# Hybrid layer: bidirectional gated linear attention, sliding-window attention and squared-ReLU MLP

A Trainium2 kernel in Tile, and a series of changes to it. Each change is traced through the code, then its result is given.

The kernel normalises and transposes eight row tiles of x into high and low F32R halves (`uth`, `utl`), and every projection listed in `seq` is 24 matmuls per half that add the products hi·hi, lo·hi and hi·lo in one PSUM bank. The weights of these projections go through a queue in the order of `seq`, with two "wh" and two "wl" slots. Sixteen sliding-window units and four GLA heads leave their results in the DRAM tiles `otd[n]`; `wout(n)` multiplies them by w_out, adds the residual and fills `zth` and `ztl` for the MLP, which runs `up` and `down` over 16 groups of 256 hidden columns. Large SBUF areas (U0 to U3, G0 to G3, S0 to S3) are single-buffered tags that one phase hands to the next. Semaphores follow from the recorded reads and writes of each tile, DRAM tiles included.

## The inputs

The reference program's inputs, by name, type and shape:

~~~text
x: float32 [1, 1024, 1024]
norm_mix_pre: float32 [1, 1024]
w_in: float32 [1, 1024, 2336]
w_gate_up_fwd: float32 [1, 16, 256]
b_gate_fwd: float32 [1, 256]
w_gate_up_bwd: float32 [1, 16, 256]
b_gate_bwd: float32 [1, 256]
gla_norm: float32 [1, 128]
swa_sink: float32 [1, 8]
rel_bias: float32 [32, 8]
w_out: float32 [1, 1024, 1024]
norm_mix_post: float32 [1, 1024]
norm_mlp_pre: float32 [1, 1024]
w_up: float32 [1, 1024, 4096]
w_down: float32 [1, 4096, 1024]
norm_mlp_post: float32 [1, 1024]
~~~

## The kernel

This version passes the check below.

~~~python
import math
from contextlib import ExitStack
import numpy as np
import concourse.bass as bass
from concourse import mybir
F32 = mybir.dt.float32
F32R = mybir.dt.float32r
I32 = mybir.dt.int32
AF = mybir.ActivationFunctionType
ALU = mybir.AluOpType
D = 1024
S = 1024
NT = 8
FF = 4096
EPS = 1e-6
BIG = 1e30
C_Q, C_K, C_V, C_GA, C_Z, C_QS, C_KS, C_VS = 0, 256, 512, 1024, 1536, 1568, 2080, 2208
KB = 256
class Stop(Exception):
    pass
def hybrid_layer(tc, x, g_mix_pre, w_in, w_gu_f, b_g_f, w_gu_b, b_g_b, gla_norm, sink, rel_bias, w_out,
                 g_mix_post, g_mlp_pre, w_up, w_down, g_mlp_post, onehot, relmask, out):
    nc = tc.nc
    with ExitStack() as ctx:
        sb = ctx.enter_context(tc.tile_pool(name="sb", bufs=1))
        ps = ctx.enter_context(tc.tile_pool(name="ps", bufs=1, space=bass.MemoryType.PSUM))
        dr = ctx.enter_context(tc.tile_pool(name="dr", bufs=1, space=bass.MemoryType.DRAM))
        BUFS = {"mm": 2, "ga": 2, "tr": 2, "lg": 2}
        def bank(tag, name="bk"):
            return ps.tile([128, 512], F32, tag=tag, bufs=BUFS[tag], name=name)
        def slot(tag, kb, dt, name, bufs=1):
            t = sb.tile([128, int(kb * KB)], dt, tag=tag, bufs=bufs, name=name)
            def cut(off, n, *shape):
                ap = t[:, int(round(off * KB)):int(round(off * KB)) + n]
                if len(shape) == 2:
                    ap = ap.rearrange("p (a b) -> p a b", a=shape[0])
                return ap
            def cut3(off, a, b):
                return cut(off, a * b, a, b)
            cut.three = cut3
            return cut
        cst = slot("cst", 3.25, F32, "cst")
        ident = cst(0, 128)
        wdiag = cst(0.5, 128)
        mask_t = sb.tile([128, 128], I32, name="mask_lt")
        mask_lt = mask_t[:, :]
        so = [1.0]
        def small(n):
            ap = cst(so[0], n)
            so[0] += n / KB
            assert so[0] <= 3.25
            return ap
        gnh = small(1)
        sgn = small(2)
        mhalf = small(8)
        nsink = small(8)
        dsc = small(32).rearrange("p (h n) -> p h n", h=4)
        rings = {}
        def tiny_ring(name, n, w):
            rings[name] = [[small(w) for _ in range(n)], 0]
        tiny_ring("misc", 16, 8)
        tiny_ring("gla", 8, 4)
        tiny_ring("swa", 16, 4)
        def tiny(n=8, ring="misc"):
            r = rings[ring]
            r[1] += 1
            return r[0][r[1] % len(r[0])][:, 0:n]
        nc.scalar.preload_act_table_set("natural_log_exp_and_others")
        nc.gpsimd.memset(ident, 1.0)
        nc.gpsimd.affine_select(out=ident, in_=ident, pattern=[[1, 128]], base=0, channel_multiplier=-1,
                                compare_op=ALU.is_equal, fill=0.0)
        nc.vector.memset(mhalf, -0.5)
        nc.vector.memset(sgn[0:64, 0:1], 1.0 / 16)
        nc.vector.memset(sgn[64:128, 0:1], -1.0 / 16)
        nc.vector.memset(sgn[0:64, 1:2], -1.0 / 16)
        nc.vector.memset(sgn[64:128, 1:2], 1.0 / 16)
        def transpose4(dst_bank, srcs):
            for i, s in enumerate(srcs):
                nc.tensor.transpose(dst_bank[:, i * 128:(i + 1) * 128], s, ident)
        def rstd_of(ss, n=1):
            r = tiny(n)
            nc.gpsimd.tensor_scalar(r, ss, EPS, None, op0=ALU.add)
            nc.gpsimd.tensor_tensor(out=r, in0=r, in1=mhalf[:, 0:n], op=ALU.pow)
            return r
        def raw_tile():
            return slot("raw", 4, F32, "raw", 2)
        w_in_r = w_in[0].rearrange("(kt p) c -> p kt c", p=128)
        def split(raw, hi, lo):
            nc.scalar.copy(hi, raw)
            nc.vector.tensor_sub(lo, raw, hi)
        class Win:
            def fetch(self, cols):
                raw = raw_tile().three(0, 8, 128)
                w = 0
                for c0, n in cols:
                    nc.sync.dma_start(raw[:, :, w:w + n], w_in_r[:, :, c0:c0 + n])
                    w += n
                hi = slot("wh", 4, F32R, "wh", 2).three(0, 8, 128)
                lo = slot("wl", 4, F32R, "wl", 2).three(0, 8, 128)
                split(raw, hi, lo)
                return hi, lo
        uth = [None, None]
        utl = [None, None]
        for hf in range(2):
            uth[hf] = slot(f"U{2 * hf}", 16, F32R, "uth").three(0, 8, 512)
            utl[hf] = slot(f"U{2 * hf + 1}", 16, F32R, "utl").three(0, 8, 512)
        def dense_half(w, half):
            hi, lo = w
            p = bank("mm", "pin")
            n = 0
            for a, b in ((hi, uth[half]), (lo, uth[half]), (hi, utl[half])):
                for kt in range(8):
                    nc.tensor.matmul(p, lhsT=a[:, kt, :], rhs=b[:, kt, :], start=n == 0, stop=n == 23)
                    n += 1
            return p
        e0 = slot("G0", 16, F32, "e0")
        e1 = slot("G1", 16, F32, "e1")
        e2 = slot("G2", 20, F32, "e2")
        e3 = slot("G3", 8, F32R, "e3")
        e4 = slot("S3", 2, F32R, "e4")
        e5 = slot("S0", 16, F32, "e5")
        s2 = slot("S2", 18, F32, "s2")
        win = Win()
        seq = [("ks", [(C_KS, 128)]), ("vs", [(C_VS, 128)])]
        seq += [(f"qs{i}", [(C_QS + 64 * i, 64), (C_QS + 64 * (i + 4), 64)]) for i in range(4)]
        for hp in range(2):
            seq += [(f"k{hp}", [(C_K + 128 * hp, 128)]), (f"q{hp}", [(C_Q + 128 * hp, 128)])]
            seq += [(f"v{h}", [(C_V + 128 * h, 128)]) for h in (2 * hp, 2 * hp + 1)]
        seq += [(f"ga{h}", [(C_GA + 128 * h, 128)]) for h in range(4)]
        queue = []
        nxt = [0]
        def fetch_next():
            if nxt[0] < len(seq):
                queue.append((seq[nxt[0]][0], win.fetch(seq[nxt[0]][1])))
                nxt[0] += 1
        def dense(name):
            nm, w = queue.pop(0)
            assert nm == name, (nm, name)
            r = [dense_half(w, 0), dense_half(w, 1)]
            fetch_next()
            return r
        gb = e0(12, 1024)
        xts = [e0(4 * t, 1024) for t in range(3)] + [e5(4 * t, 1024) for t in range(4)]
        xt = []
        def load_x(t):
            xt.append(xts[t % 7])
            nc.sync.dma_start(xt[t], x[0, t * 128:(t + 1) * 128, :])
        load_x(0)
        nc.sync.dma_start(gb, g_mix_pre.broadcast_to([128, 1024]))
        load_x(1)
        zraw = raw_tile().three(0, 8, 32)
        nc.sync.dma_start(zraw, w_in_r[:, :, C_Z:C_Z + 32])
        zw = e4.three(0, 8, 64)
        nc.scalar.copy(zw[:, :, 0:32], zraw)
        nc.vector.tensor_sub(zw[:, :, 32:64], zraw, zw[:, :, 0:32])
        load_x(2)
        load_x(3)
        for t in range(NT):
            xn = e1(4 * (t % 2), 1024)
            ss = tiny(1)
            nc.scalar.activation(xn, xt[t], AF.Square, scale=1.0 / 32, accum_out=ss)
            r = rstd_of(ss)
            nc.vector.scalar_tensor_tensor(out=xn, in0=xt[t], scalar=r, in1=gb, op0=ALU.mult, op1=ALU.mult)
            for k4 in range(2):
                p = bank("tr", "pxt")
                transpose4(p, [xn[:, (k4 * 4 + j) * 128:(k4 * 4 + j + 1) * 128] for j in range(4)])
                p3 = p.rearrange("p (a b) -> p a b", a=4)
                h_ = uth[t // 4][:, k4 * 4:k4 * 4 + 4, (t % 4) * 128:(t % 4 + 1) * 128]
                l_ = utl[t // 4][:, k4 * 4:k4 * 4 + 4, (t % 4) * 128:(t % 4 + 1) * 128]
                nc.scalar.copy(h_, p3)
                nc.vector.tensor_sub(l_, p3, h_)
            if t == 0:
                for k in range(4, 7):
                    load_x(k)
                fetch_next()
                load_x(7)
            if t == 2:
                fetch_next()
        nc.gpsimd.memset(wdiag, 1.0)
        nc.gpsimd.affine_select(out=wdiag, in_=wdiag, pattern=[[1, 128]], base=0, channel_multiplier=-1,
                                compare_op=ALU.not_equal, fill=2.0)
        nc.gpsimd.memset(mask_lt, 1)
        nc.gpsimd.affine_select(out=mask_lt, in_=mask_lt, pattern=[[1, 128]], base=0, channel_multiplier=-1,
                                compare_op=ALU.is_gt, fill=0)
        nc.gpsimd.memset(dsc, 0.0)
        nc.sync.dma_start(gnh, gla_norm.rearrange("a p -> p a"))
        sk = tiny(8)
        nc.sync.dma_start(sk, sink.broadcast_to([128, 8]))
        nc.vector.tensor_scalar(nsink, sk, -1.0, None, op0=ALU.mult)
        bias = s2.three(0, 8, 384)
        oh = s2(12, 512)[0:32]
        rb = s2(14, 8)[0:32]
        rm = e2(16, 512)[0:8]
        brow = s2(15, 512)[0:8]
        nc.sync.dma_start(oh, onehot)
        nc.sync.dma_start(rb, rel_bias)
        nc.sync.dma_start(rm, relmask.broadcast_to([8, 512]))
        pb = bank("lg", "pb")
        nc.tensor.matmul(pb[0:8, :], lhsT=rb, rhs=oh, start=True, stop=True)
        nc.vector.scalar_tensor_tensor(out=brow, in0=pb[0:8, :], scalar=-1.0, in1=rm, op0=ALU.mult, op1=ALU.add)
        bscr = dr.tile([8, 128 * 512], F32, name="bscr")
        nc.sync.dma_start(bscr.rearrange("h (c j) -> h c j", c=128), brow[:, None, :].broadcast_to([8, 128, 512]))
        for h in range(8):
            src = bscr[h, 127:127 + 511 * 128].rearrange("(c j) -> c j", j=511)[:, 0:384]
            nc.sync.dma_start(bias[:, h, :], src)
        graw = e2.three(14, 4, 128)
        gw = e3.three(4, 4, 128)
        glo = e3.three(6, 4, 128)
        nc.gpsimd.memset(graw[0:96], 0.0)
        for r0 in (0, 32, 64):
            nc.sync.dma_start(graw[r0:r0 + 16, :, 0:64], w_gu_f[0].rearrange("p (h d) -> p h d", h=4))
            nc.sync.dma_start(graw[r0 + 16:r0 + 32, :, 64:128], w_gu_b[0].rearrange("p (h d) -> p h d", h=4))
        nc.sync.dma_start(graw[96:97, :, 0:64], b_g_f.rearrange("a (h d) -> a h d", h=4))
        nc.sync.dma_start(graw[96:97, :, 64:128], b_g_b.rearrange("a (h d) -> a h d", h=4))
        nc.scalar.copy(gw[0:97], graw[0:97])
        nc.vector.tensor_sub(glo[64:97], graw[64:97], gw[64:97])
        nc.scalar.copy(gw[64:96], glo[64:96])
        nc.gpsimd.dma_start(gw[97:98], glo[96:97].bitcast(F32))
        s0 = slot("S0", 16, F32R, "s0")
        s1 = slot("S1", 20, F32R, "s1")
        kkh = [s0(0, 1024), s0(4, 1024)]
        kkl = s0(8, 1024)
        vs = s1(0, 2048).rearrange("p (b k d) -> p b k d", b=8, k=2)
        def evac_ks(half):
            sl = slice(half * 512, half * 512 + 512)
            p = pk[half]
            for kv in range(2):
                for r0 in (64 * kv, 64 - 64 * kv):
                    nc.scalar.copy(kkh[kv][r0:r0 + 64, sl], p[64 * kv:64 * kv + 64, :])
                r0 = 64 * kv
                nc.vector.tensor_sub(kkl[r0:r0 + 64, sl], p[r0:r0 + 64, :], kkh[kv][r0:r0 + 64, sl])
        def evac_vs(half):
            t = e2(16 + 2 * half, 512)
            nc.scalar.copy(t, pv[half])
            p = bank("tr", "pvt")
            transpose4(p, [t[:, j * 128:(j + 1) * 128] for j in range(4)])
            p4 = p.rearrange("p (b k d) -> p b k d", b=4, k=2)
            for kv in range(2):
                hi = vs[:, half * 4:half * 4 + 4, kv, 0:64]
                nc.scalar.copy(hi, p4[:, :, kv, :])
                nc.vector.tensor_sub(vs[:, half * 4:half * 4 + 4, kv, 64:128], p4[:, :, kv, :], hi)
        zf = e1(8, 1024)[0:32]
        zst = e3(0, 1024)
        one = tiny(1)
        ones = e1(8, 1024)[96:98]
        nc.vector.memset(ones, 1.0)
        nc.scalar.copy(zst[96:98], ones)
        def z_half(half):
            sl = slice(half * 512, half * 512 + 512)
            p = bank("mm", "pz")
            for kt in range(8):
                nc.tensor.matmul(p[0:64, :], lhsT=zw[:, kt, :], rhs=uth[half][:, kt, :], start=kt == 0, stop=kt == 7)
                if kt < 7:
                    nc.tensor.matmul(p[0:32, :], lhsT=zw[:, kt, 0:32], rhs=utl[half][:, kt, :], start=False, stop=False)
                if kt == 0:
                    nc.tensor.matmul(p[0:32, :], lhsT=zw[:, 7, 0:32], rhs=utl[half][:, 7, :], start=False, stop=False)
            nc.scalar.copy(zf[:, sl], p[32:64, :])
            nc.vector.tensor_add(zf[:, sl], p[0:32, :], zf[:, sl])
            nc.scalar.copy(zst[0:32, sl], zf[:, sl])
            nc.vector.tensor_sub(zst[32:64, sl], zf[:, sl], zst[0:32, sl])
            nc.scalar.copy(zst[64:96, sl], zf[:, sl])
        wks, wvs = queue.pop(0)[1], queue.pop(0)[1]
        pk, pv = [None, None], [None, None]
        for half in range(2):
            z_half(half)
            pk[half] = dense_half(wks, half)
            if half:
                fetch_next()
            pv[half] = dense_half(wvs, half)
            evac_ks(half)
            evac_vs(half)
        fetch_next()
        scm = e2(12.5, 264)
        scm3 = scm.rearrange("p (c j) -> p c j", j=66)
        nc.vector.memset(scm, 1.0)
        nc.vector.memset(scm3[:, :, 0:1], 0.0)
        LA2 = e2(4, 1056)
        LA = LA2.rearrange("p (c j) -> p c j", j=66)
        W2 = e2(8.25, 1056)
        W = W2.rearrange("p (c j) -> p c j", j=66)
        nc.gpsimd.memset(LA2, 0.0)
        xd = [dr.tile([128, 1024], F32, name=f"xd{h}") for h in range(4)]
        for h in range(4):
            L = e2(16 * (h % 2), 1024)
            gs = []
            for half in range(2):
                g = bank("ga", "pg")
                nc.tensor.matmul(g, lhsT=gw[0:98, h, :], rhs=zst[0:98, half * 512:half * 512 + 512],
                                 start=True, stop=True)
                nc.scalar.activation(L[:, half * 512:half * 512 + 512], g, AF.Abs)
                gs.append(g)
            nc.scalar.activation(L, L, AF.Exp, scale=-1.0)
            nc.scalar.activation(L, L, AF.Ln, bias=1.0)
            L3 = L.rearrange("p (c j) -> p c j", j=64)
            for half in range(2):
                g3 = gs[half].rearrange("p (c j) -> p c j", j=64)
                cs = slice(half * 8, half * 8 + 8)
                for r0, o0 in ((0, 1), (64, 2)):
                    nc.vector.scalar_tensor_tensor(out=LA[r0:r0 + 64, cs, o0:o0 + 64], in0=g3[r0:r0 + 64],
                                                   scalar=0.0, in1=L3[r0:r0 + 64, cs, :],
                                                   op0=ALU.min, op1=ALU.subtract)
            for c in range(4):
                nc.vector.tensor_tensor_scan(W2[:, c * 264:c * 264 + 264], scm, LA2[:, c * 264:c * 264 + 264],
                                             0.0, ALU.mult, ALU.add)
            X4 = L.rearrange("p (n e j) -> p n e j", e=2, j=64)
            W4 = W2.rearrange("p (n e j) -> p n e j", e=2, j=66)
            nc.vector.tensor_sub(X4[:, :, 0, :], W4[:, :, 0, 1:65], W4[:, :, 0, 65:66].broadcast_to([128, 8, 64]))
            nc.scalar.copy(X4[:, :, 1, :], W4[:, :, 1, 1:65])
            dd = tiny(7)
            nc.vector.tensor_add(dd, W4[:, 0:7, 1, 65], W4[:, 1:8, 0, 65])
            nc.scalar.activation(dsc[0:64, h, 0:7], dd[0:64], AF.Exp, scale=1.0 / 16)
            nc.scalar.activation(dsc[64:128, h, 1:8], dd[64:128], AF.Exp, scale=1.0 / 16)
            nc.sync.dma_start(xd[h], L)
        g3 = slot("G3", 8, F32, "g3")
        g1 = slot("G1", 16, F32, "g1")
        st_i = [0]
        def stage():
            st_i[0] += 1
            return g1(4 + 2 * (st_i[0] % 2), 512)
        qsd = [[dr.tile([128, 4, 512], F32, name=f"qsd{kv}{hf}") for hf in range(2)] for kv in range(2)]
        for i in range(4):
            pq = dense(f"qs{i}")
            for half in range(2):
                for kv in range(2):
                    st = stage().bitcast(F32R)
                    a, b = 64 * kv, 64 - 64 * kv
                    nc.scalar.mul(st[a:a + 64], pq[half][a:a + 64, :], -0.125)
                    nc.vector.scalar_tensor_tensor(out=st[b:b + 64], in0=pq[half][a:a + 64, :], scalar=-0.125,
                                                   in1=st[a:a + 64], op0=ALU.mult, op1=ALU.subtract)
                    nc.sync.dma_start(qsd[kv][half][:, i, :], st.bitcast(F32))
        otd = [dr.tile([8, 128, 128], F32, name=f"otd{n}") for n in range(8)]
        s3 = slot("S3", 2, F32, "s3")
        QSR = [s0.three(12, 4, 128), s0.three(14, 4, 128)]
        PR = [s2(12 + 1.5 * i, 384) for i in range(4)]
        PTH = s1(8, 1536).rearrange("p (j c) -> p j c", j=3)
        PTL = s1(14, 1536).rearrange("p (j c) -> p j c", j=3)
        OS = s3(0, 512)
        class Unit:
            def __init__(self, n, kv):
                self.n, self.kv = n, kv
                self.kb0 = max(n - 1, 0)
                self.nk = min(n + 1, 7) - self.kb0 + 1
                self.off = (self.kb0 - (n - 1)) * 128
                self.r0 = 64 * kv
            def load(self):
                n = self.n
                self.qs = QSR[self.kv]
                nc.gpsimd.dma_start(self.qs, qsd[self.kv][n // 4][:, :, (n % 4) * 128:(n % 4) * 128 + 128])
                self.mn, self.e4, self.dn, self.rd = [tiny(4, "swa") for _ in range(4)]
            def logits(self, i):
                kv, a, w = self.kv, self.r0, self.nk * 128
                h = kv * 4 + i
                ks = slice(self.kb0 * 128, self.kb0 * 128 + w)
                pl = bank("lg", "pl")
                nc.tensor.matmul(pl[:, 0:w], lhsT=self.qs[:, i, :], rhs=kkh[kv][:, ks], start=True, stop=False)
                nc.tensor.matmul(pl[:, 0:w], lhsT=self.qs[a:a + 64, i, :], rhs=kkl[a:a + 64, ks],
                                 start=False, stop=True)
                p_ = PR[i][:, 0:w]
                nc.vector.tensor_tensor_reduce(out=p_, in0=pl[:, 0:w], in1=bias[:, h, self.off:self.off + w],
                                               scale=1.0, scalar=nsink[:, h:h + 1], op0=ALU.add, op1=ALU.min,
                                               accum_out=self.mn[:, i:i + 1])
                nc.scalar.activation(p_, p_, AF.Exp, scale=-1.0, bias=self.mn[:, i:i + 1],
                                     accum_out=self.dn[:, i:i + 1])
            def norm(self):
                nsk = nsink[:, self.kv * 4:self.kv * 4 + 4]
                nc.vector.tensor_sub(self.e4, self.mn, nsk)
                nc.scalar.activation(self.e4, self.e4, AF.Exp)
                nc.vector.tensor_add(self.dn, self.dn, self.e4)
                nc.vector.reciprocal(self.rd, self.dn)
                for i in range(4):
                    p_ = PR[i][:, 0:self.nk * 128]
                    nc.vector.tensor_scalar(p_, p_, self.rd[:, i:i + 1], None, op0=ALU.mult)
            def trans(self, i):
                nk = self.nk
                pt = bank("tr", "ppt")
                transpose4(pt, [PR[i][:, j * 128:(j + 1) * 128] for j in range(nk)])
                p3 = pt[:, 0:nk * 128].rearrange("p (j c) -> p j c", j=nk)
                th, tl = [t[:, 0:nk, i * 128:(i + 1) * 128] for t in (PTH, PTL)]
                nc.scalar.copy(th, p3)
                nc.vector.tensor_sub(tl, p3, th)
            def pv(self):
                nk, kv, a = self.nk, self.kv, self.r0
                po = bank("lg", "pvo")
                for j in range(nk):
                    vb = vs[:, self.kb0 + j, kv, :]
                    if j < nk - 1:
                        nc.tensor.matmul(po, lhsT=vb, rhs=PTH[:, j, :], start=j == 0, stop=False)
                        nc.tensor.matmul(po[0:64, :], lhsT=vb[:, 0:64], rhs=PTL[:, j, :], start=False, stop=False)
                    else:
                        nc.tensor.matmul(po[0:64, :], lhsT=vb[:, 0:64], rhs=PTL[:, j, :], start=False, stop=False)
                        nc.tensor.matmul(po, lhsT=vb, rhs=PTH[:, j, :], start=False, stop=True)
                osl = OS[a:a + 64, :]
                nc.scalar.copy(osl, po[64:128, :])
                nc.vector.tensor_add(osl, po[0:64, :], osl)
                nc.sync.dma_start(otd[self.n][4:8, a:a + 64, :].rearrange("i p c -> p i c"),
                                  osl.rearrange("p (i c) -> p i c", i=4))
        units = [Unit(n, kv) for n in range(8) for kv in range(2)]
        uidx = [0]
        def swa_step():
            u = uidx[0]
            uidx[0] += 1
            if u == 0:
                units[0].load()
                for i in range(4):
                    units[0].logits(i)
                units[0].norm()
            if u + 1 < 16:
                units[u + 1].load()
            for i in range(4):
                units[u].trans(i)
                if u + 1 < 16:
                    units[u + 1].logits(i)
            units[u].pv()
            if u + 1 < 16:
                units[u + 1].norm()
        for _ in range(16):
            swa_step()
        gd = dr.tile([4, 128, 1024], F32, name="gd")
        g0 = slot("G0", 16, F32, "g0")
        g2 = slot("G2", 20, F32, "g2")
        QD = [g0(0, 1024), g0(4, 1024)]
        KD = [g0(8, 1024), g0(12, 1024)]
        VT = g1.three(0, 8, 128)
        Xb = g1(8, 1024)
        Eb = g1(12, 1024)
        Tb = [g2.three(0, 4, 128), g2.three(2, 4, 128)]
        KT = [g2.three(4, 4, 128), g2.three(6, 4, 128)]
        KVD = g2.three(8, 8, 128)
        ST = g2.three(12, 8, 128)
        ON = [g2(16, 512), g2(18, 512)]
        VF = [g3(0, 512), g3(2, 512)]
        OG = [g3.three(4, 4, 128), g3.three(6, 4, 128)]
        def proj_qk(hp, name, dst, scale):
            pp = dense(f"{name}{hp}")
            for half in range(2):
                sl = slice(half * 512, half * 512 + 512)
                for j in range(2):
                    r0 = 64 * j
                    nc.scalar.activation(dst[j][r0:r0 + 64, sl], pp[half][r0:r0 + 64, :], AF.Copy, scale=scale)
            for j in range(2):
                r0 = 64 * j
                nc.sync.dma_start(dst[j][64 - r0:128 - r0, :], dst[j][r0:r0 + 64, :])
        def proj_ga(h):
            pg = dense(f"ga{h}")
            for half in range(2):
                st = stage()
                nc.scalar.activation(st, pg[half], AF.Silu)
                nc.sync.dma_start(gd[h, :, half * 512:half * 512 + 512], st)
        def gla_p1(h):
            q_, k_ = QD[h % 2], KD[h % 2]
            pv = dense(f"v{h}")
            for half in range(2):
                t = VF[half]
                nc.scalar.copy(t, pv[half])
                p = bank("ga", "pvt")
                transpose4(p, [t[:, j * 128:(j + 1) * 128] for j in range(4)])
                nc.scalar.copy(VT[:, half * 4:half * 4 + 4, :], p.rearrange("p (a b) -> p a b", a=4))
            nc.sync.dma_start(Xb, xd[h])
            nc.scalar.activation(Eb, Xb, AF.Exp, scale=sgn[:, 0:1])
            nc.scalar.activation(Xb, Xb, AF.Exp, scale=sgn[:, 1:2])
            nc.vector.tensor_mul(q_, q_, Eb)
            nc.vector.tensor_mul(k_, k_, Xb)
            if h == 0:
                nc.vector.memset(ST[0:64, 0, :], 0.0)
                nc.vector.memset(ST[64:128, 7, :], 0.0)
            for half in range(2):
                paf = bank("ga", "paf")
                pab = bank("ga", "pab")
                for j in range(4):
                    c = slice((half * 4 + j) * 128, (half * 4 + j + 1) * 128)
                    o = slice(j * 128, j * 128 + 128)
                    nc.tensor.matmul(paf[:, o], lhsT=k_[0:64, c], rhs=q_[0:64, c], start=True, stop=True)
                    nc.tensor.matmul(pab[:, o], lhsT=k_[64:128, c], rhs=q_[64:128, c], start=True, stop=True)
                T = Tb[half]
                nc.vector.tensor_mul(T, pab.rearrange("p (a b) -> p a b", a=4),
                                     wdiag[:, None, :].broadcast_to([128, 4, 128]))
                nc.vector.copy_predicated(T, mask_lt[:, None, :].broadcast_to([128, 4, 128]),
                                          paf.rearrange("p (a b) -> p a b", a=4))
                pt = bank("ga", "pkt")
                transpose4(pt, [k_[:, (half * 4 + j) * 128:(half * 4 + j + 1) * 128] for j in range(4)])
                nc.scalar.copy(KT[half], pt.rearrange("p (a b) -> p a b", a=4))
                pkv = bank("ga", "pkv")
                for j in range(4):
                    nc.tensor.matmul(pkv[:, j * 128:(j + 1) * 128], lhsT=KT[half][:, j, :],
                                     rhs=VT[:, half * 4 + j, :], start=True, stop=True)
                nc.vector.tensor_mul(KVD[:, half * 4:half * 4 + 4, :], pkv.rearrange("p (a b) -> p a b", a=4),
                                     dsc[:, h, half * 4:half * 4 + 4][:, :, None].broadcast_to([128, 4, 128]))
            for s_ in range(7):
                n = s_
                nc.vector.scalar_tensor_tensor(out=ST[0:64, n + 1, :], in0=ST[0:64, n, :], scalar=dsc[0:64, h, n:n + 1],
                                               in1=KVD[0:64, n, :], op0=ALU.mult, op1=ALU.add)
                n = 7 - s_
                nc.vector.scalar_tensor_tensor(out=ST[64:128, n - 1, :], in0=ST[64:128, n, :],
                                               scalar=dsc[64:128, h, n:n + 1], in1=KVD[64:128, n, :],
                                               op0=ALU.mult, op1=ALU.add)
        def gla_p2(h):
            q_ = QD[h % 2]
            for half in range(2):
                po = bank("ga", "po")
                ss = tiny(4, "gla")
                for j in range(4):
                    n = half * 4 + j
                    o = slice(j * 128, j * 128 + 128)
                    nc.tensor.matmul(po[:, o], lhsT=Tb[half][:, j, :], rhs=VT[:, n, :], start=True, stop=False)
                    nc.tensor.matmul(po[:, o], lhsT=q_[:, n * 128:n * 128 + 128], rhs=ST[:, n, :],
                                     start=False, stop=True)
                on = ON[half]
                for j in range(4):
                    o = slice(j * 128, j * 128 + 128)
                    nc.scalar.activation(on[:, o], po[:, o], AF.Square, accum_out=ss[:, j:j + 1])
                nc.gpsimd.tensor_scalar(ss, ss, 1.0 / 128, EPS, op0=ALU.mult, op1=ALU.add)
                rs = tiny(4, "gla")
                nc.gpsimd.tensor_tensor(out=rs, in0=ss, in1=mhalf[:, 0:4], op=ALU.pow)
                nc.vector.tensor_mul(on.rearrange("p (a b) -> p a b", a=4), po.rearrange("p (a b) -> p a b", a=4),
                                     rs[:, :, None].broadcast_to([128, 4, 128]))
                pt = bank("ga", "pot")
                transpose4(pt, [on[:, j * 128:(j + 1) * 128] for j in range(4)])
                og = OG[half]
                nc.scalar.activation(og, pt.rearrange("p (a b) -> p a b", a=4), AF.Copy, scale=gnh)
                for j in range(4):
                    nc.sync.dma_start(otd[half * 4 + j][h], og[:, j, :])
        for hp in range(2):
            proj_qk(hp, "k", KD, 1.0)
            proj_qk(hp, "q", QD, 0.125)
            for h in (2 * hp, 2 * hp + 1):
                gla_p1(h)
                gla_p2(h)
        for h in range(4):
            proj_ga(h)
        wo_ = [slot(f"U{i}", 16, F32R, f"wo{i}").three(0, 4, 1024) for i in range(4)]
        woh = [wo_[2 * (kt // 4)][:, kt % 4, :] for kt in range(8)]
        wol = [wo_[2 * (kt // 4) + 1][:, kt % 4, :] for kt in range(8)]
        for kt in range(8):
            raw = raw_tile()(0, 1024)
            if kt < 4:
                nc.sync.dma_start(raw, w_out[0, kt * 128:(kt + 1) * 128, :])
            else:
                for j in range(2):
                    r0 = 512 + 64 * (kt - 4 + 4 * j)
                    nc.sync.dma_start(raw[64 * j:64 * j + 64], w_out[0, r0:r0 + 64, :])
            split(raw, woh[kt], wol[kt])
        zth, ztl = [None, None], [None, None]
        OTL = None
        for hf, (a, b, kb) in enumerate((("G0", "G1", 16), ("S0", "S1", 20))):
            zth[hf] = slot(a, 16, F32R, "zth").three(0, 8, 512)
            t = slot(b, kb, F32R, "ztl")
            ztl[hf] = t.three(0, 8, 512)
            if hf:
                OTL = t.three(16, 8, 128)
        b2 = slot("G2", 20, F32, "b2")
        b3 = slot("G3", 8, F32R, "b3")
        OTF = b2.three(0, 8, 128)
        GT = slot("S3", 2, F32, "gt").three(0, 4, 128)
        GB1 = b2(4, 1024)
        GB2 = b2(8, 1024)
        XB = b2(12, 1024)
        TB = b2(16, 1024)
        OTH = [b3.three(0, 8, 128), b3.three(4, 8, 128)]
        hd = [dr.tile([128, 1024], F32, name=f"hd{n}") for n in range(8)]
        def wout(n):
            if n == 0:
                nc.sync.dma_start(GB1, g_mix_post.broadcast_to([128, 1024]))
                nc.sync.dma_start(GB2, g_mlp_pre.broadcast_to([128, 1024]))
            th, tl = OTH[n % 2], OTL
            nc.sync.dma_start(OTF, otd[n].rearrange("k p c -> p k c"))
            nc.sync.dma_start(GT, gd[:, :, n * 128:(n + 1) * 128].rearrange("h p c -> p h c"))
            nc.vector.tensor_mul(OTF[:, 0:4, :], OTF[:, 0:4, :], GT)
            nc.scalar.copy(th, OTF)
            nc.vector.tensor_sub(tl, OTF, th)
            nc.sync.dma_start(XB, x[0, n * 128:(n + 1) * 128, :])
            tg = ("mm", "lg", "ga")[n % 3]
            pm = [bank(tg, "pm0"), bank(tg, "pm1")]
            for c in range(2):
                sl = slice(c * 512, c * 512 + 512)
                for w_ in (woh, wol):
                    for kt in range(8):
                        nc.tensor.matmul(pm[c], lhsT=th[:, kt, :], rhs=w_[kt][:, sl],
                                         start=(w_ is woh and kt == 0), stop=False)
            for c in range(2):
                sl = slice(c * 512, c * 512 + 512)
                for kt in range(8):
                    nc.tensor.matmul(pm[c], lhsT=tl[:, kt, :], rhs=woh[kt][:, sl], start=False, stop=kt == 7)
            s2 = tiny(2)
            for c in range(2):
                nc.scalar.activation(TB[:, c * 512:c * 512 + 512], pm[c], AF.Square, scale=1.0 / 32,
                                     accum_out=s2[:, c:c + 1])
            ss = tiny(1)
            nc.vector.tensor_add(ss, s2[:, 0:1], s2[:, 1:2])
            r = rstd_of(ss)
            for c in range(2):
                sl = slice(c * 512, c * 512 + 512)
                nc.vector.scalar_tensor_tensor(out=TB[:, sl], in0=pm[c], scalar=r, in1=GB1[:, sl],
                                               op0=ALU.mult, op1=ALU.mult)
            nc.vector.tensor_add(XB, XB, TB)
            nc.sync.dma_start(hd[n], XB)
            ss = tiny(1)
            nc.scalar.activation(TB, XB, AF.Square, scale=1.0 / 32, accum_out=ss)
            r = rstd_of(ss)
            nc.vector.scalar_tensor_tensor(out=TB, in0=XB, scalar=r, in1=GB2, op0=ALU.mult, op1=ALU.mult)
            hf, tt = n // 4, n % 4
            for k4 in range(2):
                p = bank("tr", "pzt")
                transpose4(p, [TB[:, (k4 * 4 + j) * 128:(k4 * 4 + j + 1) * 128] for j in range(4)])
                p3 = p.rearrange("p (a b) -> p a b", a=4)
                h_ = zth[hf][:, k4 * 4:k4 * 4 + 4, tt * 128:(tt + 1) * 128]
                l_ = ztl[hf][:, k4 * 4:k4 * 4 + 4, tt * 128:(tt + 1) * 128]
                nc.scalar.copy(h_, p3)
                nc.vector.tensor_sub(l_, p3, h_)
        for n in range(8):
            wout(n)
        acc_ = [slot(f"U{i}", 16, F32, f"acc{i}").three(0, 4, 1024) for i in range(2)]
        ACC = [acc_[t // 4][:, t % 4, :] for t in range(8)]
        ma = [slot("S2", 16, F32R, "ma0"), slot("U2", 16, F32R, "ma1")]
        aslot = [(m(8 * i, 1024), m(8 * i + 4, 1024)) for m in ma for i in range(2)]
        mp = [slot("U3", 16, F32R, "mp0"), slot("G2", 16, F32R, "mp1")]
        mp3 = slot("G3", 8, F32R, "mp2")
        pairs = [None, None] + [(m(8 * i, 1024), m(8 * i + 4, 1024)) for m in mp for i in range(2)]
        pairs.append((mp3(0, 1024), mp3(4, 1024)))
        rt_ = slot("S3", 2, F32, "rt")
        RT = [rt_(0, 512)]
        w_up_r = w_up[0].rearrange("(kt p) c -> p kt c", p=128)
        pr = [0]
        rt_i = [0]
        mmt = ["mm", "lg", "ga", "tr"]
        mm_i = [0]
        def mlp_bank():
            mm_i[0] += 1
            return bank(mmt[mm_i[0] % 4], "pmlp")
        def pair():
            o = pairs[pr[0] % 7]
            pr[0] += 1
            if o is None:
                o = (slot("wh", 4, F32R, "wh", 2)(0, 1024), slot("wl", 4, F32R, "wl", 2)(0, 1024))
            return o
        def fetch_up(f):
            raw = raw_tile().three(0, 8, 128)
            nc.sync.dma_start(raw, w_up_r[:, :, f * 128:(f + 1) * 128])
            hi, lo = [t.rearrange("p (a b) -> p a b", a=8) for t in pair()]
            split(raw, hi, lo)
            return hi, lo
        def fetch_dn(f):
            raw = raw_tile()(0, 1024)
            nc.sync.dma_start(raw, w_down[0, f * 128:(f + 1) * 128, :])
            hi, lo = pair()
            split(raw, hi, lo)
            return hi, lo
        def up(f, w):
            hi, lo = w
            ah, al = aslot[f % 4]
            for half in range(2):
                p = mlp_bank()
                n = 0
                for a, b in ((hi, zth[half]), (lo, zth[half]), (hi, ztl[half])):
                    for kt in range(8):
                        nc.tensor.matmul(p, lhsT=a[:, kt, :], rhs=b[:, kt, :], start=n == 0, stop=n == 23)
                        n += 1
                rt = RT[0]
                rt_i[0] += 1
                sl = slice(half * 512, half * 512 + 512)
                nc.scalar.activation(rt, p, AF.Relu)
                nc.vector.tensor_mul(rt, rt, rt)
                nc.scalar.copy(ah[:, sl], rt)
                nc.vector.tensor_sub(al[:, sl], rt, ah[:, sl])
        def down(g, ws, last):
            if last:
                fa, fb = slot("G0", 16, F32, "fa"), slot("G1", 16, F32, "fb")
                GB3 = fa(0, 1024)
                HB = [fa(4, 1024), fa(8, 1024)]
                nc.sync.dma_start(GB3, g_mlp_post.broadcast_to([128, 1024]))
            for t in range(NT):
                if last:
                    hb = HB[t % 2]
                    nc.sync.dma_start(hb, hd[t])
                for c in range(2):
                    sl = slice(c * 512, c * 512 + 512)
                    p = mlp_bank()
                    n = 0
                    for j, (hi, lo) in enumerate(ws):
                        ah, al = aslot[(2 * g + j) % 4]
                        ts_ = slice(t * 128, t * 128 + 128)
                        for a, b in ((ah, hi), (ah, lo), (al, hi)):
                            nc.tensor.matmul(p, lhsT=a[:, ts_], rhs=b[:, sl], start=n == 0, stop=n == 5)
                            n += 1
                    if g == 0:
                        nc.vector.tensor_copy(ACC[t][:, sl], p)
                    else:
                        nc.vector.tensor_add(ACC[t][:, sl], p, ACC[t][:, sl])
                if last:
                    acc = ACC[t]
                    tmp = fb(4 * (t % 2), 1024)
                    ss = tiny(1)
                    nc.scalar.activation(tmp, acc, AF.Square, scale=1.0 / 32, accum_out=ss)
                    r = rstd_of(ss)
                    nc.vector.scalar_tensor_tensor(out=tmp, in0=acc, scalar=r, in1=GB3, op0=ALU.mult, op1=ALU.mult)
                    nc.vector.tensor_add(tmp, tmp, hb)
                    nc.sync.dma_start(out[0, t * 128:(t + 1) * 128, :], tmp)
        NG = FF // 256
        jobs = [("u", 0), ("u", 1)]
        for g in range(NG):
            if g + 1 < NG:
                jobs += [("u", 2 * g + 2), ("u", 2 * g + 3)]
            jobs += [("d", 2 * g), ("d", 2 * g + 1)]
        fetched = []
        fi = [0]
        def fetch_job():
            if fi[0] < len(jobs):
                k, f = jobs[fi[0]]
                fetched.append(fetch_up(f) if k == "u" else fetch_dn(f))
                fi[0] += 1
        for _ in range(6):
            fetch_job()
        up(0, fetched[0])
        fetch_job()
        up(1, fetched[1])
        fetch_job()
        ji = 2
        for g in range(NG):
            if g + 1 < NG:
                for k in range(2):
                    up(2 * g + 2 + k, fetched[ji])
                    ji += 1
                    fetch_job()
            down(g, [fetched[ji], fetched[ji + 1]], g == NG - 1)
            ji += 2
            fetch_job()
            fetch_job()
def _onehot():
    rel = np.arange(-255, 256)
    nb = 16
    ret = (rel > 0).astype(np.int32) * nb
    n = np.abs(rel)
    me = nb // 2
    large = me + (np.log(np.maximum(n, 1).astype(np.float32) / me) / math.log(128 / me) * (nb - me)).astype(np.int32)
    large = np.minimum(large, nb - 1)
    b = ret + np.where(n < me, n, large)
    oh = np.zeros((32, 512), np.float32)
    oh[b, np.arange(511)] = 1.0
    mask = np.zeros((1, 512), np.float32)
    mask[0, :511] = np.where(n <= 128, 0.0, BIG)
    return oh, mask
_INS = ["x", "norm_mix_pre", "w_in", "w_gate_up_fwd", "b_gate_fwd", "w_gate_up_bwd", "b_gate_bwd", "gla_norm",
        "swa_sink", "rel_bias", "w_out", "norm_mix_post", "norm_mlp_pre", "w_up", "w_down", "norm_mlp_post"]
_OUTS = [((1, S, D), "float32")]
def kernel(**inputs):
    import concourse.bacc as _bacc
    import concourse.tile as _tile
    from concourse.bass_utils import run_bass_kernel_spmd as _run
    nc = _bacc.Bacc("TRN2", target_bir_lowering=False, num_devices=1)
    arrays, args = {}, []
    oh, mask = _onehot()
    named = [(n, np.ascontiguousarray(inputs[n])) for n in _INS] + [("onehot", oh), ("relmask", mask)]
    for name, a in named:
        arrays[f"in_{name}_dram"] = a
        args.append(nc.dram_tensor(f"in_{name}_dram", a.shape, mybir.dt.from_np(a.dtype), kind="ExternalInput").ap())
    for i, (shape, dtype) in enumerate(_OUTS):
        dt = mybir.dt.from_np(np.dtype(dtype))
        args.append(nc.dram_tensor(f"out_{i}_dram", shape, dt, kind="ExternalOutput").ap())
    with _tile.TileContext(nc, schedule_with_timeline_sim=True) as tc:
        hybrid_layer(tc, *args)
    r = _run(nc, [arrays], core_ids=[0])
    return r.results[0]["out_0_dram"]
~~~

## The check

Each version is built for the chip and then run in the instruction-level simulator with its race detector on. The run must end, and the outputs must be finite and agree with the reference within bounds. A version can fail by a data race (a PSUM bank conflict among them), a semaphore race, a deadlock, NaN or inf, wrong values, a read of memory that it has not written, or a refusal by the build. The simulator fills memory that was never written with NaN and refuses most reads of bytes that still belong to an earlier tile. Tile gives a tile its slot at its first write; tiles of one tag take their slots in the order in which the code first writes them, while other ready work may be reordered; a deadlock over slots is found when the kernel is built.

## Change 1, to the kernel above

This one passes the check and is taken as given; a later change starts from it.

~~~diff
--- before.py
+++ after.py
@@ -121,11 +121,11 @@
         e5 = slot("S0", 16, F32, "e5")
         s2 = slot("S2", 18, F32, "s2")
         win = Win()
-        seq = [("ks", [(C_KS, 128)]), ("vs", [(C_VS, 128)])]
+        seq = [("vs", [(C_VS, 128)]), ("ks", [(C_KS, 128)]),
+               ("k0", [(C_K, 128)]), ("q0", [(C_Q, 128)]), ("v0", [(C_V, 128)]), ("v1", [(C_V + 128, 128)])]
         seq += [(f"qs{i}", [(C_QS + 64 * i, 64), (C_QS + 64 * (i + 4), 64)]) for i in range(4)]
-        for hp in range(2):
-            seq += [(f"k{hp}", [(C_K + 128 * hp, 128)]), (f"q{hp}", [(C_Q + 128 * hp, 128)])]
-            seq += [(f"v{h}", [(C_V + 128 * h, 128)]) for h in (2 * hp, 2 * hp + 1)]
+        seq += [("k1", [(C_K + 128, 128)]), ("q1", [(C_Q + 128, 128)]),
+                ("v2", [(C_V + 256, 128)]), ("v3", [(C_V + 384, 128)])]
         seq += [(f"ga{h}", [(C_GA + 128 * h, 128)]) for h in range(4)]
         queue = []
         nxt = [0]
@@ -259,16 +259,16 @@
             nc.scalar.copy(zst[0:32, sl], zf[:, sl])
             nc.vector.tensor_sub(zst[32:64, sl], zf[:, sl], zst[0:32, sl])
             nc.scalar.copy(zst[64:96, sl], zf[:, sl])
-        wks, wvs = queue.pop(0)[1], queue.pop(0)[1]
+        wvs, wks = queue.pop(0)[1], queue.pop(0)[1]
         pk, pv = [None, None], [None, None]
         for half in range(2):
             z_half(half)
-            pk[half] = dense_half(wks, half)
+            pv[half] = dense_half(wvs, half)
             if half:
                 fetch_next()
-            pv[half] = dense_half(wvs, half)
+            pk[half] = dense_half(wks, half)
+            evac_vs(half)
             evac_ks(half)
-            evac_vs(half)
         fetch_next()
         scm = e2(12.5, 264)
         scm3 = scm.rearrange("p (c j) -> p c j", j=66)
@@ -318,7 +318,7 @@
             st_i[0] += 1
             return g1(4 + 2 * (st_i[0] % 2), 512)
         qsd = [[dr.tile([128, 4, 512], F32, name=f"qsd{kv}{hf}") for hf in range(2)] for kv in range(2)]
-        for i in range(4):
+        def proj_qs(i):
             pq = dense(f"qs{i}")
             for half in range(2):
                 for kv in range(2):
@@ -413,9 +413,7 @@
             units[u].pv()
             if u + 1 < 16:
                 units[u + 1].norm()
-        for _ in range(16):
-            swa_step()
-        gd = dr.tile([4, 128, 1024], F32, name="gd")
+        otr = [[dr.tile([128, 512], F32, name=f"otr{h}_{hf}") for hf in range(2)] for h in range(4)]
         g0 = slot("G0", 16, F32, "g0")
         g2 = slot("G2", 20, F32, "g2")
         QD = [g0(0, 1024), g0(4, 1024)]
@@ -445,7 +443,11 @@
             for half in range(2):
                 st = stage()
                 nc.scalar.activation(st, pg[half], AF.Silu)
-                nc.sync.dma_start(gd[h, :, half * 512:half * 512 + 512], st)
+                o_ = VF[half]
+                nc.sync.dma_start(o_, otr[h][half])
+                nc.vector.tensor_mul(st, st, o_)
+                for j in range(4):
+                    nc.sync.dma_start(otd[half * 4 + j][h], st[:, j * 128:j * 128 + 128])
         def gla_p1(h):
             q_, k_ = QD[h % 2], KD[h % 2]
             pv = dense(f"v{h}")
@@ -517,15 +519,28 @@
                 transpose4(pt, [on[:, j * 128:(j + 1) * 128] for j in range(4)])
                 og = OG[half]
                 nc.scalar.activation(og, pt.rearrange("p (a b) -> p a b", a=4), AF.Copy, scale=gnh)
-                for j in range(4):
-                    nc.sync.dma_start(otd[half * 4 + j][h], og[:, j, :])
-        for hp in range(2):
-            proj_qk(hp, "k", KD, 1.0)
-            proj_qk(hp, "q", QD, 0.125)
-            for h in (2 * hp, 2 * hp + 1):
-                gla_p1(h)
-                gla_p2(h)
+                nc.sync.dma_start(otr[h][half], og.rearrange("p a b -> p (a b)"))
+        def swa(k):
+            for _ in range(k):
+                swa_step()
+        proj_qk(0, "k", KD, 1.0)
+        proj_qk(0, "q", QD, 0.125)
+        gla_p1(0)
+        gla_p2(0)
+        gla_p1(1)
+        gla_p2(1)
+        for i in range(4):
+            proj_qs(i)
+        swa(4)
+        proj_qk(1, "k", KD, 1.0)
+        proj_qk(1, "q", QD, 0.125)
+        gla_p1(2)
+        gla_p2(2)
+        swa(4)
+        gla_p1(3)
+        gla_p2(3)
         for h in range(4):
+            swa(1)
             proj_ga(h)
         wo_ = [slot(f"U{i}", 16, F32R, f"wo{i}").three(0, 4, 1024) for i in range(4)]
         woh = [wo_[2 * (kt // 4)][:, kt % 4, :] for kt in range(8)]
@@ -540,13 +555,10 @@
                     nc.sync.dma_start(raw[64 * j:64 * j + 64], w_out[0, r0:r0 + 64, :])
             split(raw, woh[kt], wol[kt])
         zth, ztl = [None, None], [None, None]
-        OTL = None
         for hf, (a, b, kb) in enumerate((("G0", "G1", 16), ("S0", "S1", 20))):
             zth[hf] = slot(a, 16, F32R, "zth").three(0, 8, 512)
             t = slot(b, kb, F32R, "ztl")
             ztl[hf] = t.three(0, 8, 512)
-            if hf:
-                OTL = t.three(16, 8, 128)
         b2 = slot("G2", 20, F32, "b2")
         b3 = slot("G3", 8, F32R, "b3")
         OTF = b2.three(0, 8, 128)
@@ -555,16 +567,15 @@
         GB2 = b2(8, 1024)
         XB = b2(12, 1024)
         TB = b2(16, 1024)
-        OTH = [b3.three(0, 8, 128), b3.three(4, 8, 128)]
+        OTH = b3.three(0, 8, 128)
+        OTL = b3.three(4, 8, 128)
         hd = [dr.tile([128, 1024], F32, name=f"hd{n}") for n in range(8)]
         def wout(n):
             if n == 0:
                 nc.sync.dma_start(GB1, g_mix_post.broadcast_to([128, 1024]))
                 nc.sync.dma_start(GB2, g_mlp_pre.broadcast_to([128, 1024]))
-            th, tl = OTH[n % 2], OTL
+            th, tl = OTH, OTL
             nc.sync.dma_start(OTF, otd[n].rearrange("k p c -> p k c"))
-            nc.sync.dma_start(GT, gd[:, :, n * 128:(n + 1) * 128].rearrange("h p c -> p h c"))
-            nc.vector.tensor_mul(OTF[:, 0:4, :], OTF[:, 0:4, :], GT)
             nc.scalar.copy(th, OTF)
             nc.vector.tensor_sub(tl, OTF, th)
             nc.sync.dma_start(XB, x[0, n * 128:(n + 1) * 128, :])
@@ -607,6 +618,8 @@
                 nc.scalar.copy(h_, p3)
                 nc.vector.tensor_sub(l_, p3, h_)
         for n in range(8):
+            if n < 4:
+                swa(1)
             wout(n)
         acc_ = [slot(f"U{i}", 16, F32, f"acc{i}").three(0, 4, 1024) for i in range(2)]
         ACC = [acc_[t // 4][:, t % 4, :] for t in range(8)]
@@ -755,7 +768,7 @@
     for i, (shape, dtype) in enumerate(_OUTS):
         dt = mybir.dt.from_np(np.dtype(dtype))
         args.append(nc.dram_tensor(f"out_{i}_dram", shape, dt, kind="ExternalOutput").ap())
-    with _tile.TileContext(nc, schedule_with_timeline_sim=True) as tc:
+    with _tile.TileContext(nc) as tc:
         hybrid_layer(tc, *args)
     r = _run(nc, [arrays], core_ids=[0])
     return r.results[0]["out_0_dram"]
~~~

## Change 2, to the kernel above

~~~diff
--- before.py
+++ after.py
@@ -259,16 +259,16 @@
             nc.scalar.copy(zst[0:32, sl], zf[:, sl])
             nc.vector.tensor_sub(zst[32:64, sl], zf[:, sl], zst[0:32, sl])
             nc.scalar.copy(zst[64:96, sl], zf[:, sl])
-        wks, wvs = queue.pop(0)[1], queue.pop(0)[1]
+        wvs, wks = queue.pop(0)[1], queue.pop(0)[1]
         pk, pv = [None, None], [None, None]
         for half in range(2):
             z_half(half)
-            pk[half] = dense_half(wks, half)
+            pv[half] = dense_half(wvs, half)
             if half:
                 fetch_next()
-            pv[half] = dense_half(wvs, half)
+            pk[half] = dense_half(wks, half)
+            evac_vs(half)
             evac_ks(half)
-            evac_vs(half)
         fetch_next()
         scm = e2(12.5, 264)
         scm3 = scm.rearrange("p (c j) -> p c j", j=66)
~~~

The change swaps the names given to the first two queue entries, and swaps the order of the two projections and of their evacuations in each half. Two things are to be checked: whether `wvs` and `wks` receive the columns that `seq` fetched for `vs` and `ks`, and whether the two "mm" banks and the "wh" and "wl" slots are released in time for their next tiles.

`seq` still begins `("ks", [(C_KS, 128)]), ("vs", [(C_VS, 128)])`, and `fetch_next` appends to `queue` in that order. The right side of `wvs, wks = queue.pop(0)[1], queue.pop(0)[1]` is evaluated left to right, so `wvs` receives the ks weights and `wks` the vs weights. These pops drop the name, so the assertion in `dense` does not see them.

`pv[half]` is therefore the key projection, which `evac_vs` transposes into `vs`, and `pk[half]` is the value projection, which `evac_ks` puts into `kkh` and `kkl`. `logits` multiplies queries by values, and `pv` averages keys. Both are finite and 128 columns wide, so everything runs, and each `otd[n][4:8]` carries finite wrong numbers through w_out into the output.

The slots hold. Of three "mm" tiles per half, the third takes the bank of `pz` after the reads in `z_half`, and the next `pz` follows `evac_vs`. The inner `fetch_next` reuses the first-fetched "wh" and "wl" slots after `dense_half(wvs, 1)`, their last reader. Only the binding is wrong, and it makes the output wrong.

Verdict: it gives wrong values.

Result: the version gave wrong values.

~~~text
output 0 (1, 1024, 1024): relative error 7.468e-02 (under 2e-2 is asked for); farthest at (0, 1013, 801): 8.460738182067871 for 17.707548141479492
~~~

## Change 3, on top of change 1

This one passes the check and is taken as given; later changes start from it.

~~~diff
--- before.py
+++ after.py
@@ -562,7 +562,6 @@
         b2 = slot("G2", 20, F32, "b2")
         b3 = slot("G3", 8, F32R, "b3")
         OTF = b2.three(0, 8, 128)
-        GT = slot("S3", 2, F32, "gt").three(0, 4, 128)
         GB1 = b2(4, 1024)
         GB2 = b2(8, 1024)
         XB = b2(12, 1024)
~~~

## Change 4, on top of change 3

~~~diff
--- before.py
+++ after.py
@@ -767,7 +767,7 @@
     for i, (shape, dtype) in enumerate(_OUTS):
         dt = mybir.dt.from_np(np.dtype(dtype))
         args.append(nc.dram_tensor(f"out_{i}_dram", shape, dt, kind="ExternalOutput").ap())
-    with _tile.TileContext(nc) as tc:
+    with _tile.TileContext(nc, schedule_with_timeline_sim=True) as tc:
         hybrid_layer(tc, *args)
     r = _run(nc, [arrays], core_ids=[0])
     return r.results[0]["out_0_dram"]
~~~

The change passes `schedule_with_timeline_sim=True` to `TileContext` again and leaves the kernel body as it is. Two things are to be checked: whether every single-buffered slot, `S0` and `S1` included, can be handed to its next tile under the reordered schedule, and whether the data passed through `otr`, `otd` and `qsd` stays ordered from writer to reader by tracked dependencies.

Tiles of one tag take their slot in code order, so it is enough that at each hand-over the old tile's last access stands above the new tile's first write. G0 passes to `g0` in `proj_qk(0, "k", KD, 1.0)`; G1, G2 and G3 pass to `g1`, `g2` and `g3` in `gla_p1(0)`; all four pass on in `wout(0)`, below `proj_ga(3)`. S0 and S1 go to `zth[1]` and `ztl[1]` in `wout(4)`, below the sixteenth `swa_step`. U0 to U3 change after `proj_ga(3)` and after `wout(7)`; S2 and S3, and G2 and G3 once more, go to the MLP below `wout(7)`, and G0 and G1 go to the last `down`, below `up(31)`. The earliest unscheduled instruction thus always finds its slot released, whatever ran ahead, and no circle can form.

`otr`, `otd` and `qsd` are tiles of the `dr` pool, so their accesses are recorded too. `proj_qs` stores `qsd` before `load` reads it, `gla_p2` stores `otr[h][half]` before `proj_ga(h)`, and `otd` is filled before its `wout`. Each read waits for the store's completion semaphore, which the Trainium skill's page "DMA: Bandwidth & Descriptors" names as the ordering between dependent DMAs.

Verdict: it passes the check.

Result: the version passed the check.

## Change 5, on top of change 3

~~~diff
--- before.py
+++ after.py
@@ -519,7 +519,8 @@
                 transpose4(pt, [on[:, j * 128:(j + 1) * 128] for j in range(4)])
                 og = OG[half]
                 nc.scalar.activation(og, pt.rearrange("p (a b) -> p a b", a=4), AF.Copy, scale=gnh)
-                nc.sync.dma_start(otr[h][half], og.rearrange("p a b -> p (a b)"))
+                for j in range(4):
+                    nc.sync.dma_start(otd[half * 4 + j][h], og[:, j, :])
         def swa(k):
             for _ in range(k):
                 swa_step()
@@ -767,7 +768,7 @@
     for i, (shape, dtype) in enumerate(_OUTS):
         dt = mybir.dt.from_np(np.dtype(dtype))
         args.append(nc.dram_tensor(f"out_{i}_dram", shape, dt, kind="ExternalOutput").ap())
-    with _tile.TileContext(nc) as tc:
+    with _tile.TileContext(nc, schedule_with_timeline_sim=True) as tc:
         hybrid_layer(tc, *args)
     r = _run(nc, [arrays], core_ids=[0])
     return r.results[0]["out_0_dram"]
~~~

The change makes `gla_p2` store `og` into `otd` in four pieces rather than into `otr`, and turns on the timeline-simulation flag. Two things are to be checked: whether `otr[h][half]` has been written when `proj_ga` loads it into `VF[half]`, and whether `otd[half * 4 + j][h]` holds the gated head output when `wout` reads it.

`proj_ga` runs `nc.sync.dma_start(o_, otr[h][half])`, with `o_ = VF[half]`, and then `nc.vector.tensor_mul(st, st, o_)`. The store that filled this DRAM tile was `nc.sync.dma_start(otr[h][half], og.rearrange("p a b -> p (a b)"))` in `gla_p2`, and the diff deletes it. All eight `otr` tiles are declared with 128 × 512 = 65536 elements each and now receive none. The first load is `proj_ga(0)` with half 0: it reads `otr[0][0]`, where every element is still the NaN fill. The check breaks at this load. On a chip the gate would multiply whatever that DRAM held before, so the fault is real there too.

The second place fails by the same cause. `gla_p2` now stores the ungated `og[:, j, :]` into `otd[half * 4 + j][h]`. `proj_ga` comes later in the code and writes the same bytes from `st`, the product with the unwritten tile, so `wout` would read that product. It is met second, because the load of `otr[0][0]` precedes the multiply and those stores.

Verdict: it produces NaN or inf.

Result: the version produced NaN or inf.

~~~text
NonfiniteError: otr0_0_594 has 65536 nan elements, 100%
~~~

## Change 6, on top of change 3

~~~diff
--- before.py
+++ after.py
@@ -536,7 +536,7 @@
         proj_qk(1, "q", QD, 0.125)
         gla_p1(2)
         gla_p2(2)
-        swa(4)
+        swa(2)
         gla_p1(3)
         gla_p2(3)
         for h in range(4):
@@ -767,7 +767,7 @@
     for i, (shape, dtype) in enumerate(_OUTS):
         dt = mybir.dt.from_np(np.dtype(dtype))
         args.append(nc.dram_tensor(f"out_{i}_dram", shape, dt, kind="ExternalOutput").ap())
-    with _tile.TileContext(nc) as tc:
+    with _tile.TileContext(nc, schedule_with_timeline_sim=True) as tc:
         hybrid_layer(tc, *args)
     r = _run(nc, [arrays], core_ids=[0])
     return r.results[0]["out_0_dram"]
~~~

The change reduces the second `swa(4)` call to `swa(2)` and turns on the timeline-simulation flag. Two things are to be checked: whether the `swa` calls together run `pv` for all sixteen units, so that every `otd[n][4:8]` is written before `wout(n)` reads it, and whether the last read of `s0` and `s1` precedes the first write of `zth[1]` and `ztl[1]`.

`swa_step` advances `uidx` by one and runs `units[u].pv()` once. The calls now make 4 + 2 + 4 × 1 + 4 × 1 = 14 steps, u = 0 to 13. `units` is built with n outermost and kv innermost, so unit u belongs to block u // 2. Units 14 and 15, both halves of block 7, are left. Step 13 loads unit 14 and computes its logits, but its `pv` belongs to step 14, which is not called.

`pv` fills `otd[self.n][4:8, a:a + 64, :]`. For n = 7 those 4 × 128 × 128 = 65536 elements, half of the [8, 128, 128] tile, stay unwritten; `proj_ga` fills entries 0 to 3. `wout(0)` to `wout(6)` find whole tiles, because units 0 to 13 cover blocks 0 to 6. `wout(7)` loads all of `otd[7]` into `OTF` and takes in the NaN half. A chip would read stale DRAM there.

The hand-over holds: step 13 has the last reads of `s0` and `s1` and stands before `wout(3)`, while `zth[1]` and `ztl[1]` are first written in `wout(4)`.

Verdict: it produces NaN or inf.

Result: the version produced NaN or inf.

~~~text
NonfiniteError: otd7_592 has 65536 nan elements, 50%
~~~
